# A change to a kernel

A Trainium2 kernel in raw Bass. Each change is traced through the code before it is run; then its result is given, and at the end why.

## The inputs

From the reference program:

~~~python
D_MODEL = 1024
BATCH = 1
SEQ = 2048
DEPTH = 1
D_LRU = D_MODEL // 2
D_CM = D_MODEL - D_LRU
D_MIX = D_LRU + D_CM
LRU_HEADS = 8
LRU_HEAD_DIM = D_LRU // LRU_HEADS
CM_GROUPS = 8
CONV_SHORT = 4
CONV_LONG = 31
LRU_C = 8.0
D_FF = ((8 * D_MODEL + 3 * 256 - 1) // (3 * 256)) * 256
D_IN = 2 * D_LRU + 2 * D_CM
EPS = 1e-6
kernel_name = "hymba_style_rglru_conformer_hybrid"
_drawn_inputs = setup_inputs
def setup_inputs(seed: int = 0) -> dict:
    key = jax.random.key(seed)
    ks = jax.random.split(key, 24)
    f32 = jnp.float32
    def nrm(k, shape, fan_in, scale=1.0):
        return jax.random.normal(k, shape, f32) * (scale * fan_in ** -0.5)
    def gain(k, shape):
        return 1.0 + 0.05 * jax.random.normal(k, shape, f32)
    def bias(k, shape):
        return 0.02 * jax.random.normal(k, shape, f32)
    u = jax.random.uniform(ks[9], (DEPTH, D_LRU), f32, 0.9, 0.999)
    a0 = u ** (1.0 / LRU_C)
    lru_lambda = jnp.log(a0) - jnp.log1p(-a0)
    return {
        "x": jax.random.normal(ks[0], (BATCH, SEQ, D_MODEL), f32),
        "norm_mix": gain(ks[1], (DEPTH, D_MODEL)),
        "w_in": nrm(ks[2], (DEPTH, D_MODEL, D_IN), D_MODEL),
        "conv4_w": nrm(ks[3], (DEPTH, CONV_SHORT, D_LRU), CONV_SHORT),
        "conv4_b": bias(ks[4], (DEPTH, D_LRU)),
        "gate_a_w": nrm(ks[5], (DEPTH, LRU_HEADS, LRU_HEAD_DIM, LRU_HEAD_DIM), LRU_HEAD_DIM),
        "gate_a_b": bias(ks[6], (DEPTH, D_LRU)),
        "gate_x_w": nrm(ks[7], (DEPTH, LRU_HEADS, LRU_HEAD_DIM, LRU_HEAD_DIM), LRU_HEAD_DIM),
        "gate_x_b": bias(ks[8], (DEPTH, D_LRU)),
        "lru_lambda": lru_lambda,
        "dw31_w": nrm(ks[10], (DEPTH, CONV_LONG, D_CM), CONV_LONG),
        "dw31_b": bias(ks[11], (DEPTH, D_CM)),
        "cm_ln_g": gain(ks[12], (DEPTH, D_CM)),
        "cm_ln_b": bias(ks[13], (DEPTH, D_CM)),
        "out_norm_lru": gain(ks[14], (DEPTH, D_LRU)),
        "out_norm_cm": gain(ks[15], (DEPTH, D_CM)),
        "w_out": nrm(ks[16], (DEPTH, D_MIX, D_MODEL), D_MIX, 0.5),
        "norm_ffn": gain(ks[17], (DEPTH, D_MODEL)),
        "w_gate": nrm(ks[18], (DEPTH, D_MODEL, D_FF), D_MODEL),
        "w_up": nrm(ks[19], (DEPTH, D_MODEL, D_FF), D_MODEL),
        "w_down": nrm(ks[20], (DEPTH, D_FF, D_MODEL), D_FF, 0.5),
        "norm_final": gain(ks[21], (D_MODEL,)),
    }
def setup_inputs(seed=0):
    import zlib
    import numpy as np
    out = dict(_drawn_inputs(seed))
    spreads = {}
    factors = {'gate_a_b': 8.0,
     'gate_x_b': 8.0,
     'dw31_b': 4.316,
     'cm_ln_g': 2.988,
     'cm_ln_b': 8.0,
     'out_norm_lru': 4.092,
     'out_norm_cm': 3.473,
     'norm_ffn': 3.088}
    for name, (base, spread) in spreads.items():
        noise = np.random.default_rng([zlib.crc32(name.encode()), seed]).standard_normal(out[name].shape)
        drawn = base * np.exp(spread * noise) if base else spread * noise
        out[name] = __import__('jax').numpy.asarray(drawn.astype(out[name].dtype))
    for name, factor in factors.items():
        out[name] = (out[name] * factor).astype(out[name].dtype)
    return out
~~~

## The kernel

This version passes the check below. Parts that the changes do not touch are left out, as marked.

~~~python
from contextlib import ExitStack
import concourse.bass as bass
from concourse import mybir
ALU = mybir.AluOpType
ACT = mybir.ActivationFunctionType
F32 = mybir.dt.float32
F32R = mybir.dt.float32r
BF16 = mybir.dt.bfloat16
P = 128
TILE = 512
KIB = 1024
EPS = 1e-6
LRU_C = 8.0
SCRATCH = 1024
def hybrid_block(nc, x, norm_mix, w_in, conv4_w, conv4_b, gate_a_w, gate_a_b, gate_x_w, gate_x_b,
                 lru_lambda, dw31_w, dw31_b, cm_ln_g, cm_ln_b, out_norm_lru, out_norm_cm,
                 w_out, norm_ffn, w_gate, w_up, w_down, norm_final, out):
    S, D = x.shape[1], x.shape[2]
    CH = conv4_b.shape[1]
    NJ = CH // P
    KD = D // P
    KH = KD // 2
    F = w_gate.shape[2]
    TAPS4, TAPS31 = conv4_w.shape[1], dw31_w.shape[1]
    HALF = 2 * TILE
    NH = S // HALF
    NS = HALF // TILE
    NT = S // P
    TPH = HALF // P
    UNITS = NH * NJ
    PPAIRS = 2 * UNITS
    FI = F // P // 2
# ... lines 33 to 43 left out
    R_DW, R_DWB = 0, TAPS31
    R_C4 = R_DWB + 1
    R_C4B = R_C4 + TAPS4
    R_BA, R_BX, R_LAM, R_LNG, R_LNB, R_ONL, R_ONC = range(R_C4B + 1, R_C4B + 8)
    NR = R_ONC + 1
# ... lines 49 to 54 left out
    with ExitStack() as ctx:
        base = (nc.sbuf_base + 63) // 64 * 64
        def at(name, shape, dt, offset):
            return nc.alloc_sbuf_tensor_at(name, shape, dt, offset=base + offset)
        def sem(name):
            return ctx.enter_context(nc.semaphore(name))
# ... lines 61 to 68 left out
        b_hi = [at(f"b_hi{s}", [P, 3, KH, P], F32R, o * KIB) for s, o in enumerate((192, 144))]
        b_lo = [at(f"b_lo{s}", [P, 3, KH, P], F32R, o * KIB) for s, o in enumerate((198, 150))]
        t_hi = [at(f"t_hi{s}", [P, 4, KH, P], F32R, o * KIB) for s, o in enumerate((0, 168))]
        t_lo = [at(f"t_lo{s}", [P, 4, KH, P], F32R, o * KIB) for s, o in enumerate((8, 176))]
        t_sum = [at(f"t_sum{s}", [P, 4, KH, P], F32, o * KIB) for s, o in enumerate((8, 176))]
# ... lines 74 to 79 left out
        f_raw = [at(f"f_raw{s}", [P, 2, HALF], F32, o * KIB) for s, o in enumerate((136, 160))]
        f_hi = [at(f"f_hi{s}", [P, 2, HALF], F32R, o * KIB) for s, o in enumerate((120, 32, 16))]
        f_lo = [at(f"f_lo{s}", [P, 2, HALF], F32R, o * KIB) for s, o in enumerate((64, 80, 96))]
        wd_raw = [at(f"wd_raw{s}", [P, 2, 2, TILE], F32, o * KIB) for s, o in enumerate((184, 192))]
        wd_hi = [at(f"wd_hi{s}", [P, 2, TILE], F32R, o * KIB) for s, o in enumerate((128, 40, 24))]
        wd_lo = [at(f"wd_lo{s}", [P, 2, TILE], F32R, o * KIB) for s, o in enumerate((72, 88, 104))]
        x2_at = (0, 4, 8, 12, 48, 52, 112, 116, 144, 148, 152, 156, 168, 172, 176, 180)
        x2 = [at(f"x2_{t}", [P, D], F32, o * KIB) for t, o in enumerate(x2_at)]
        gfin = at("gfin", [P, D], F32, 200 * KIB)
        junk2 = at("junk2", [P, D], BF16, 214 * KIB)
        w_hi = [at(f"w_hi{s}", [P, 2, KD, P], F32R, (64 + 16 * s) * KIB) for s in range(2)]
        w_lo = [at(f"w_lo{s}", [P, 2, KD, P], F32R, (72 + 16 * s) * KIB) for s in range(2)]
# ... lines 92 to 94 left out
        c_lo = at("c_lo", [P, HALF], F32R, 116 * KIB)
        prod = [at(f"prod{n}", [P, HALF], F32, o * KIB) for n, o in enumerate((180, 112))]
        gw_hi = at("gw_hi", [P, NJ, 2, P], F32R, 120 * KIB)
        gw_lo = at("gw_lo", [P, NJ, 2, P], F32R, 124 * KIB)
        w_raw = [at(f"w_raw{s}", [P, 2, KD, P], F32, o * KIB) for s, o in enumerate((128, 136, 200, 208))]
        h2t = [at(f"h2t{s}", [P, KD, P], F32, (136 + 4 * s) * KIB) for s in range(2)]
        uw = at("uw", [P, HALF], F32, 144 * KIB)
        su = at("su", [P, HALF], F32, 148 * KIB)
        ib = at("ib", [P, HALF], F32, 152 * KIB)
        sg = at("sg", [P, HALF], F32, 156 * KIB)
        dst = [at(f"dst{s}", [P, HALF], F32, (160 + 4 * s) * KIB) for s in range(2)]
        y_raw = [at(f"y_raw{n}", [P, KD, P], F32, o * KIB) for n, o in enumerate((90, 112, 144, 148, 156))]
        y_hi = [at(f"y_hi{n}", [P, KD, P], F32R, o * KIB) for n, o in enumerate((104, 120, 152, 160, 164))]
        y_lo = [at(f"y_lo{n}", [P, KD, P], F32R, o * KIB) for n, o in enumerate((96, 124, 156, 164, 180))]
        xt = [at(f"xt{s}", [P, D], F32, o * KIB) for s, o in enumerate((168, 172, 176, 160, 164))]
# ... lines 110 to 115 stand in the diff
        ny = [at(f"ny{m}", [P, NJ, TILE], F32, o * KIB) for m, o in enumerate((200, 72, 152, 72))]
        nsq = [at(f"nsq{m}", [P, NJ, TILE], F32, o * KIB) for m, o in enumerate((208, 80, 160, 80))]
        g_row = at("g_row", [P, D], F32, 204 * KIB)
        hn = [at(f"hn{s}", [P, D], F32, (208 + 4 * s) * KIB) for s in range(2)]
        junk = at("junk", [P, D], BF16, 216 * KIB)
        o = 218 * KIB
        def small(name, n, dt=F32):
            nonlocal o
            t = at(name, [P, n], dt, o)
            o += (4 * n + 31) // 32 * 32
            return t
        ident = small("ident", P)
        mean_w = small("mean_w", P)
        par = small("par", NJ * NR)
        rate = small("rate", NJ)
        rate2 = small("rate2", NJ)
        sp = [small(f"sp{n}", NJ) for n in range(4)]
        ssq = small("ssq", NT)
        rstd = small("rstd", NT)
        rms = small("rms", 2 * NT)
# ... lines 136 to 141 stand in the diff
        par_rows = hn[0]
        DOWN_ORDER = (5, 2, 3, 4, 1, 6, 7)
        WD = {1: ((0, 0), (1, 1), ALU.add), 2: ((0, 0),), 3: ((0, 1), (1, 1), ALU.subtract),
              4: ((1, 0), (0, 0), ALU.subtract), 5: ((1, 1),), 6: ((0, 0), (0, 1), ALU.add), 7: ((1, 0), (1, 1), ALU.add)}
        PLUS, MINUS = ALU.add, ALU.subtract
        TO = {1: ((0, 0, PLUS), (1, 1, PLUS)), 2: ((1, 0, PLUS), (1, 1, MINUS)), 3: ((0, 1, PLUS), (1, 1, PLUS)),
              4: ((0, 0, PLUS), (1, 0, PLUS)), 5: ((0, 0, MINUS), (0, 1, PLUS)), 6: ((1, 1, PLUS),), 7: ((0, 0, PLUS),)}
        CHUNKS = ((0, 2), (2, 4), (4, 5), (5, 7), (7, 9), (9, 11))
        assert CHUNKS[-1][1] == FI
        SPP = len(CHUNKS)
        STEPS = [(p, k) for p in range(7) for k in range(SPP)]
# ... lines 153 to 168 left out
        def col(j, r):
            return par[:, j * NR + r:j * NR + r + 1]
        ps = [ctx.enter_context(nc.psum_tensor(f"ps{b}", [P, TILE], F32)) for b in range(4)]
        acc = ctx.enter_context(nc.psum_tensor("acc", [P, HALF], F32))
        ps += [acc[:, 0:TILE], acc[:, TILE:HALF]]
        ps += [ctx.enter_context(nc.psum_tensor(f"ps{b}", [P, TILE], F32)) for b in (6, 7)]
        ps = [b[:, :] for b in ps]
# ... lines 176 to 183 left out
        s_dve = sem("dve_step")
# ... lines 185 to 205 left out
        s_glu = sem("glu_done")
        s_conv31 = sem("conv31_done")
# ... lines 208 to 218 left out
        s_dst = [sem(f"d_stored{s}") for s in range(2)]
# ... lines 220 to 238 left out
        s_yhi = sem("y_hi_ready")
# ... lines 240 to 271 left out
        s_dld = [sem(f"down_operands_loaded{n}") for n in range(2)]
        s_dhi = sem("down_hi_ready")
        s_dlo = sem("down_lo_ready")
        s_down = sem("down_done")
        s_downf = sem("down_read")
        s_x2ld = [sem(f"x2_loaded{r}") for r in range(2)]
        s_fsq = sem("final_row_ready")
        s_ost = sem("out_stored")
        MH = 2 * FI
# ... lines 281 to 293 stand in the diff
        TURN_FIRST = {(1, 0, 0): 0, (1, 0, 4): 1, (1, 1, 0): 2, (1, 1, 4): 3}
        TURN_REST_FIRST = {(0, 0, 0): 4, (0, 0, 3): 5, (0, 0, 6): 6, (0, 1, 1): 7}
        TURN_REST = {(0, 0, 1): 4, (0, 0, 5): 5, (0, 1, 1): 6, (0, 1, 5): 7}
        GATES_REST = (0, 0, 5)
        NORM_BETWEEN = (0, 1, 2)
        LOAD_AT, SUM_AT = 9, (11, 12)
        A_LO_POOL = {(0, 0): 1, (0, 1): 2, (0, 6): 3}
        A_LO_DVE = {(0, 2): 1, (0, 3): 2, (0, 4): 3, (0, 5): 4}
# ... lines 302 to 311 left out
        def aux_x(g):
            return g if g < TPH else g + NS * (NJ - 1)
        def aux_g(u, st):
            return (TPH if u < NJ - 1 else NT) + NS * u + st
        FOLDS = [(0, "mean"), (0, "lru"), (0, "var"), (1, "var"), (1, "cm")]
        FOLDS += [(2, "mean"), (2, "var"), (2, "lru"), (3, "mean"), (2, "cm"), (3, "var"), (3, "lru"), (3, "cm")]
        def folded(m, what):
            return 2 * (FOLDS.index((m, what)) + 1)
        def yb(w):
            return w % 2 + 2 * (w // TPH) if w else 4
        AUX_USES = NT + NS * UNITS
# ... lines 323 to 326 left out
        def w_out_gain(k):
            return col(k % NJ, R_ONL if k < NJ else R_ONC)
        block = ctx.enter_context(nc.Block())
        @block.sync
        def _(sp_):
# ... lines 332 to 346 left out
            def store_d(u):
                h, j = divmod(u, NJ)
                sp_.wait_ge(s_conv31, u + 1)
                sp_.dma_start(d_scr[j, :, h * HALF:(h + 1) * HALF], dst[u % 2][:, :]).then_inc(s_dst[u % 2], 16)
# ... lines 351 to 382 left out
            def units_stored(n):
                for s in range(2):
                    sp_.wait_ge(s_dst[s], 16 * n // 2)
# ... lines 386 to 397 left out
            def load_y(w):
# ... lines 399 to 407 left out
                sp_.dma_start(y_raw[yb(w)][:, NJ:KD], d_scr[:, :, cols].rearrange("j p s -> p j s")).then_inc(s_yl[w % 2], 16)
# ... lines 409 to 434 left out
            for u in range(UNITS):
# ... lines 436 to 440 left out
                elif u == UNITS - 1:
# ... lines 442 to 447 left out
                    sp_.wait_ge(s_glu, (NS + 1) * UNITS)
# ... lines 449 to 531 left out
            def store_operand(m, h, i, at_step):
                step = FI * h + at_step
                source, done = {3: (gt[:, 0, 0:TILE], (s_fm, 3 * step + 1)), 4: (gt[:, 1, TILE:HALF], (s_fm, 3 * step + 3)),
# ... lines 535 to 537 left out
                sp_.wait_ge(*done)
# ... lines 539 to 629 left out
        def _(pool):
# ... lines 631 to 637 left out
            g.memset(glu[0][:, 0:PAD31], 0.0).then_inc(s_init, 1)
            g.memset(glu[1][:, 0:PAD31], 0.0).then_inc(s_init, 1)
# ... lines 640 to 642 left out
            def split_lo(q):
                pool.wait_ge(s_whi, q + 1)
                g.tensor_tensor(w_lo[q % 2][:, :, :, :], w_raw[q % 2][:, :, :, :], f32(w_hi[q % 2][:, :, :, :]),
                                ALU.subtract).then_inc(s_wlo, 1)
            def output(u):
                pool.wait_ge(s_h, u + 1)
                g.tensor_tensor(gel[u % 2][:, :], gel[u % 2][:, :], cv[u % 2][:, :], ALU.mult).then_inc(s_fin, 1)
            pool.wait_ge(s_whi, 1)
            for e in range(2):
                for c in (slice(0, KH), slice(KH, KD)):
                    ins = g.tensor_tensor(w_lo[0][:, e, c], w_raw[0][:, e, c], f32(w_hi[0][:, e, c]), ALU.subtract)
            ins.then_inc(s_wlo, 1)
            split_lo(1)
            def gated(u):
                h, j = divmod(u, NJ)
                s = u % 2
                for st in range(NS):
# ... lines 660 to 662 left out
                    g.tensor_tensor(t, t, sg[:, st * TILE:(st + 1) * TILE], ALU.mult).then_inc(s_glu, 1)
                halo = gh[:, j * PAD31:(j + 1) * PAD31]
                if h == 0:
                    pool.wait_ge(s_glu, (NS + 1) * u + NS)
                    g.tensor_copy(halo, glu[s][:, HALF:HALF + PAD31]).then_inc(s_glu, 1)
                else:
                    pool.wait_ge(s_conv31, u - 1)
                    g.tensor_copy(glu[s][:, 0:PAD31], halo).then_inc(s_glu, 1)
            def gated_input(u):
                pool.wait_ge(s_ir, NS * (u + 1))
                pool.wait_ge(s_clo, u + 1)
                g.tensor_tensor(cv[u % 2][:, :], cv[u % 2][:, :], ib[:, :], ALU.mult).then_inc(s_ic, 1)
            def decay(u):
                pool.wait_ge(s_te, 2 * (u + 1))
                g.tensor_tensor(uw[:, :], uw[:, :], su[:, :], ALU.mult).then_inc(s_p, 1)
            def decay_square(u):
                pool.wait_ge(s_two, u + 1)
                g.tensor_tensor(su[:, :], su[:, :], uw[:, :], ALU.mult).then_inc(s_q, 1)
            def short_sums(u):
# ... lines 682 to 684 left out
                g.tensor_tensor(c[:, :], c[:, :], prod[0][:, :], ALU.add).then_inc(s_cadd, 1)
                pool.wait_ge(s_cadd, 2 * u + 1)
                pool.wait_ge(s_prod, 3 * u + 2)
                g.tensor_tensor(c[:, :], c[:, :], prod[1][:, :], ALU.add).then_inc(s_cadd, 1)
                pool.wait_ge(s_cadd, 2 * u + 2)
                pool.wait_ge(s_prod, 3 * u + 3)
                g.tensor_tensor(c[:, :], c[:, :], prod[0][:, :], ALU.add).then_inc(s_conv4, 1)
            def scan_input(u):
                pool.wait_ge(s_root, u + 1)
                pool.wait_ge(s_ic, u + 1)
                g.tensor_tensor(su[:, :], su[:, :], cv[u % 2][:, :], ALU.mult).then_inc(s_sic, 1)
            def fold(m, what):
                into = ny[m] if what == "lru" else nsq[m]
# ... lines 698 to 700 left out
                g.tensor_tensor(into[:, 0:2], source[:, 0:2], source[:, 2:4], ALU.add).then_inc(s_fold, 1)
                pool.wait_ge(s_fold, folded(m, what) - 1)
                g.tensor_tensor(into[:, 0], into[:, 0], into[:, 1], ALU.add).then_inc(s_fold, 1)
            def y_lo_part(w):
# ... lines 705 to 710 left out
                else:
                    g.tensor_tensor(y_lo[yb(w)][:, :, :], y_raw[yb(w)][:, :, :], f32(y_hi[yb(w)][:, :, :]),
                                    ALU.subtract).then_inc(s_ylo, 1)
            gated(0)
            for u in range(UNITS):
# ... lines 716 to 730 left out
                if u < UNITS - 1:
                    pool.wait_ge(s_chi, u + 1)
                    g.tensor_tensor(c_lo[:, :], cv[u % 2][:, :], f32(c_hi[:, :]), ALU.subtract).then_inc(s_clo, 1)
# ... lines 734 to 784 left out
            def hidden(m, i, n):
# ... lines 786 to 789 left out
                g.tensor_tensor(tile, tile, source[:, :], ALU.mult).then_inc(s_fm, 1)
            def quad_sums(k, part):
                pool.wait_ge(s_qld, 64 * (k + 1))
                for n, (into, x1, op, x2_, waits) in enumerate(((3, 2, ALU.add, 3, 0), (2, 0, ALU.subtract, 2, 1),
# ... lines 794 to 798 left out
                    g.tensor_tensor(quad[:, into], quad[:, x1], quad[:, x2_], op).then_inc(s_qs, 1)
# ... lines 800 to 860 left out
        def _(act):
            a = nc.scalar
            steps = [0]
            def step(ins):
                steps[0] += 1
                ins.then_inc(s_act, 1)
                act.wait_ge(s_act, steps[0])
# ... lines 868 to 872 left out
            def x_std(g):
                act.wait_ge(*x_loaded(g))
                step(a.activation(junk[:, :], xt[xb(g)][:, :], ACT.Square, accum_out=ssq[:, g:g + 1]))
                a.activation(rstd[:, g:g + 1], ssq[:, g:g + 1], ACT.Sqrt, bias=eps[:, 0:1], scale=1.0 / D).then_inc(s_std, 1)
            def x_hi(g):
                i = g % TPH
                for b in range(2):
# ... lines 880 to 884 left out
                    a.copy(h_hi[:, 4 * b:4 * b + 4, i * P:(i + 1) * P],
                           ps[6 + b].rearrange("p (k s) -> p k s", k=4)).then_inc(s_hhi, 1)
# ... lines 887 to 892 left out
            def norm_std(m, bank):
                act.wait_ge(s_var, m + 1)
                a.activation(nrs[m][:, :], ps[bank], ACT.Sqrt, bias=eps[:, 0:1]).then_inc(s_nstd, 1)
            def norm_rms_lru(m, bank):
                act.wait_ge(s_rm2, m + 1)
                a.activation(rms[:, 8 * m:8 * m + 8:2], ps[bank][:, 0:4], ACT.Sqrt, bias=eps[:, 0:1]).then_inc(s_rsty, 1)
            def norm_rms_cm(m, bank):
                act.wait_ge(s_rm1, m + 1)
                a.activation(rms[:, 8 * m + 1:8 * m + 8:2], ps[bank][:, 0:4], ACT.Sqrt, bias=eps[:, 0:1]).then_inc(s_rsts, 1)
# ... lines 902 to 912 left out
            def evacuate(u, st, first):
                s = u % 2
                cols = slice(st * TILE, (st + 1) * TILE)
                done = 2 * u + (1 if first else 2)
                act.wait_ge(s_pair[2 * st], done)
                if first:
                    if st == 0 and u >= 2:
                        act.wait_ge(s_conv31, u - 1)
                        act.wait_ge(s_glu, (NS + 1) * (u - 1))
                    a.copy(glu[s][:, PAD31 + st * TILE:PAD31 + (st + 1) * TILE], ps[2 * st]).then_inc(s_free[2 * st], 1)
                else:
                    if st == 0 and u >= 1:
                        act.wait_ge(s_prod, (TAPS4 - 1) * u)
                    a.copy(xl[:, PAD4 + st * TILE:PAD4 + (st + 1) * TILE], ps[2 * st]).then_inc(s_free[2 * st], 1)
# ... lines 927 to 931 left out
                act.wait_ge(s_pair[2 * st + 1], done)
                if first:
                    if u >= 1:
                        act.wait_ge(s_glu, (NS + 1) * (u - 1) + st + 1)
                    a.activation(sg[:, cols], ps[2 * st + 1], ACT.Sigmoid).then_inc(s_free[2 * st + 1], 1)
                else:
                    if st == 0 and u >= 2:
                        act.wait_ge(s_yst[s], 16 * (u // 2))
                    a.activation(gel[s][:, cols], ps[2 * st + 1], ACT.Gelu_apprx_tanh).then_inc(s_free[2 * st + 1], 1)
# ... lines 941 to 953 left out
            def short_product(u, k):
# ... lines 955 to 959 left out
                if k == 2 and u >= 1:
                    act.wait_ge(s_aux_done[1], aux_g(u - 1, NS - 1) + 1)
# ... lines 962 to 965 left out
            def gates(u, tiles=range(NS)):
                j = u % NJ
                for st in tiles:
# ... lines 969 to 972 left out
                    a.activation(uw[:, cols], ps[6], ACT.Sigmoid, bias=col(j, R_BA)).then_inc(s_rr, 1)
# ... lines 974 to 976 left out
                    a.activation(ib[:, cols], ps[7], ACT.Sigmoid, bias=col(j, R_BX)).then_inc(s_ir, 1)
            def gate_functions(u):
                j = u % NJ
                act.wait_ge(s_rr, NS * (u + 1))
# ... lines 981 to 984 left out
                a.activation(uw[:, :], uw[:, :], ACT.Identity, bias=1.0).then_inc(s_te, 1)
            def two_minus(u):
                act.wait_ge(s_p, u + 1)
                a.activation(su[:, :], uw[:, :], ACT.Identity, scale=-1.0, bias=two[:, 0:1]).then_inc(s_two, 1)
            def root(u):
                act.wait_ge(s_q, u + 1)
                a.activation(su[:, :], su[:, :], ACT.Sqrt).then_inc(s_root, 1)
                a.activation(uw[:, :], uw[:, :], ACT.Identity, scale=-1.0, bias=1.0).then_inc(s_a, 1)
            def w_out_hi(n):
# ... lines 994 to 996 left out
                for e in range(2):
                    ins = a.activation(wo_hi[:, 2 * n + e], w_raw[n][:, e].rearrange("p k c -> p (k c)"),
                                       ACT.Copy, scale=w_out_gain(2 * n + e))
                ins.then_inc(s_whi, 1)
            def c_split(u):
                act.wait_ge(s_conv4, u + 1)
                if u >= 1:
                    act.wait_ge(s_aux_done[1], aux_g(u - 1, NS - 1) + 1)
# ... lines 1005 to 1021 left out
            for u in range(UNITS):
# ... lines 1023 to 1064 left out
                if u == N0:
                    squares_lru(0)
                    squares_cm(0)
                if u == N0 + 1:
                    norm_std(0, 7)
                    norm_rms_lru(0, 6)
                if u == N0 + 2:
                    norm_rms_cm(0, 6)
            def y_split(w):
                act.wait_ge(s_yl[w % 2], 32 * (w // 2 + 1))
                if w >= 3:
                    act.wait_ge(s_out[3], w - 1)
                if w in DIRECT:
                    act.wait_ge(s_ysw, 2 * NJ)
                    cols = slice((w - DIRECT[0]) * P, (w - DIRECT[0] + 1) * P)
                    a.copy(y_hi[yb(w)][:, 0:NJ], y_raw[yb(w)][:, 0:NJ])
                    a.copy(y_hi[yb(w)][:, NJ:KD], nd[1][:, :, cols]).then_inc(s_yhi, 1)
                else:
                    a.copy(y_hi[yb(w)][:, :, :], y_raw[yb(w)][:, :, :]).then_inc(s_yhi, 1)
            act.wait_ge(s_dst[1], 16 * (UNITS // 2 - 1))
            y_split(0)
            w_out_hi(1)
            w_out_hi(2)
            gates(UNITS - 1, range(1))
            w_out_hi(3)
            gates(UNITS - 1, range(1, NS))
            gate_functions(UNITS - 1)
            y_split(1)
            squares_lru(1)
            squares_cm(1)
            act.wait_ge(s_fin, UNITS - 1)
            y_split(2)
# ... lines 1097 to 1100 left out
            def h2_copy(w):
# ... lines 1102 to 1105 left out
                for b in range(2):
                    act.wait_ge(s_tr[b], w + 1)
                    a.copy(h2t[w % 2][:, 4 * b:4 * b + 4], ps[6 + b].rearrange("p (k s) -> p k s", k=4)
                           ).then_inc(s_h2c, 1)
            def row_std(w):
                act.wait_ge(s_outf[3], w + 1)
                step(a.activation(junk[:, :], row[w % 4][:, :], ACT.Square, accum_out=ssq[:, w:w + 1]))
                a.activation(rstd[:, w:w + 1], ssq[:, w:w + 1], ACT.Sqrt, bias=eps[:, 0:1], scale=1.0 / D
# ... lines 1114 to 1283 left out
            a.activation(rms[:, 0:1], ssq[:, 0:1], ACT.Identity, bias=eps[:, 0:1], scale=1.0 / D).then_inc(s_std2, 1)
# ... lines 1285 to 1293 left out
        def _(dve):
            v = nc.vector
            steps = [0]
            def step(ins):
                steps[0] += 1
                ins.then_inc(s_dve, 1)
                dve.wait_ge(s_dve, steps[0])
            def x_norm(g):
                dve.wait_ge(s_std, g + 1)
                step(v.reciprocal(rstd[:, g:g + 1], rstd[:, g:g + 1]))
                if g == 0:
                    dve.wait_ge(s_gmix, 16)
                v.scalar_tensor_tensor(out=xt[xb(g)][:, :], in0=xt[xb(g)][:, :], scalar=rstd[:, g:g + 1],
                                       in1=g_row[:, :], op0=ALU.mult, op1=ALU.mult).then_inc(s_xn, 1)
            def x_lo(g):
                i = g % TPH
                for b in range(2):
                    dve.wait_ge(s_hhi, 2 * g + b + 1)
                    cols = slice(i * P, (i + 1) * P)
                    v.tensor_tensor(h_lo[:, 4 * b:4 * b + 4, cols], ps[6 + b].rearrange("p (k s) -> p k s", k=4),
                                    f32(h_hi[:, 4 * b:4 * b + 4, cols]), ALU.subtract).then_inc(s_hlo, 1)
            def parameters():
                dve.wait_ge(s_part, 1)
                v.tensor_copy(par[:, :], ps[3][:, 0:NJ * NR]).then_inc(s_parc, 1)
            def decay_input():
                dve.wait_ge(s_parc, 1)
                lam = par[:, R_LAM:NJ * NR:NR]
                step(v.tensor_scalar(sp[1][:, :], lam, -1.0, None, ALU.mult))
                v.tensor_tensor(sp[0][:, :], lam, sp[1][:, :], ALU.min).then_inc(s_parc, 1)
            def decay_rate():
                lam = par[:, R_LAM:NJ * NR:NR]
                e, z, z2, poly = sp[1], sp[0], sp[2], sp[3]
                dve.wait_ge(s_rate, 1)
                step(v.tensor_scalar(z[:, :], e[:, :], 2.0, None, ALU.add))
                step(v.reciprocal(z[:, :], z[:, :]))
                step(v.tensor_tensor(z[:, :], z[:, :], e[:, :], ALU.mult))
                step(v.tensor_tensor(z2[:, :], z[:, :], z[:, :], ALU.mult))
                top = 10
                step(v.tensor_scalar(poly[:, :], z2[:, :], 1.0 / (2 * top + 1), 1.0 / (2 * top - 1), ALU.mult, ALU.add))
                for n in range(top - 2, -1, -1):
                    step(v.tensor_tensor(poly[:, :], poly[:, :], z2[:, :], ALU.mult))
                    step(v.tensor_scalar(poly[:, :], poly[:, :], 1.0 / (2 * n + 1), None, ALU.add))
                step(v.tensor_tensor(poly[:, :], poly[:, :], z[:, :], ALU.mult))
                step(v.tensor_scalar(z2[:, :], lam, -1.0, 0.0, ALU.mult, ALU.max))
                step(v.scalar_tensor_tensor(out=poly[:, :], in0=poly[:, :], scalar=2.0, in1=z2[:, :],
                                            op0=ALU.mult, op1=ALU.add))
                v.tensor_scalar(rate[:, :], poly[:, :], LRU_C / 2, None, ALU.mult).then_inc(s_rate, 1)
                v.tensor_scalar(rate2[:, :], poly[:, :], -LRU_C, None, ALU.mult).then_inc(s_rate, 1)
            def gate_weights_lo():
# ... lines 1343 to 1348 stand in the diff
            x_lo(1)
            for g in range(3, TPH):
                x_norm(g)
                x_lo(g - 1)
                if g == 6:
                    parameters()
# ... lines 1355 to 1360 stand in the diff
                v.tensor_tensor(nd[m][:, :, :], nd[m][:, :, :], ps[bank][:, None, :].broadcast_to([P, NJ, TILE]),
                                ALU.subtract).then_inc(s_dc, 1)
            def norm_scale(m):
                dve.wait_ge(s_nstd, m + 1)
                step(v.reciprocal(nrs[m][:, :], nrs[m][:, :]))
                dve.wait_ge(s_sq, m + 1)
                v.tensor_tensor(nd[m][:, :, :], nd[m][:, :, :], nrs[m][:, None, :].broadcast_to([P, NJ, TILE]),
                                ALU.mult).then_inc(s_dn, 1)
            def norm_rms(m):
                dve.wait_ge(s_rsty, m + 1)
                dve.wait_ge(s_rsts, m + 1)
                v.reciprocal(rms[:, 8 * m:8 * m + 8], rms[:, 8 * m:8 * m + 8]).then_inc(s_rms, 1)
            def scan(u):
                h, j = divmod(u, NJ)
                s = u % 2
                dve.wait_ge(s_sic, u + 1)
                dve.wait_ge(s_a, u + 1)
                if u == NJ:
                    dve.wait_ge(s_hl, NJ)
                v.tensor_tensor_scan(cv[s][:, :], uw[:, :], su[:, :], 0.0 if h == 0 else hl[:, j:j + 1],
                                     ALU.mult, ALU.add).then_inc(s_h, 1)
                if h == 0:
                    dve.wait_ge(s_h, u + 1)
                    v.tensor_copy(hl[:, j:j + 1], cv[s][:, HALF - 1:HALF]).then_inc(s_hl, 1)
            def w_out_lo(n):
                dve.wait_ge(s_whi, PPAIRS + n + 1)
                for e in range(2):
                    k = 2 * n + e
                    ins = v.scalar_tensor_tensor(out=wo_lo[:, k], in0=w_raw[n][:, e].rearrange("p k c -> p (k c)"),
                                                 scalar=w_out_gain(k), in1=f32(wo_hi[:, k]),
                                                 op0=ALU.mult, op1=ALU.subtract)
                ins.then_inc(s_wlo, 1)
            def add_row(w, between=None):
                if w == 4:
                    norm_rms(1)
                if w % 4 == 0:
                    dve.wait_ge(s_rms, w // 4 + 1)
                dve.wait_ge(s_xr[w % 4], 16 * (w // 4 + 1 + (w % 4 >= 2)))
                line = row[w % 4]
                for group in range(2):
                    if group and between:
                        between()
                    for dh in range(2):
                        e = 2 * group + dh
                        cols = slice(dh * TILE, (dh + 1) * TILE)
                        dve.wait_ge(s_out[e], w + 1)
                        if group:
                            dve.wait_ge(s_outf[dh], w + 1)
                        v.scalar_tensor_tensor(out=line[:, cols], in0=ps[e],
                                               scalar=rms[:, 2 * w + group:2 * w + group + 1],
                                               in1=line[:, cols], op0=ALU.mult, op1=ALU.add).then_inc(s_outf[e], 1)
            def short_taps(u):
                c = cv[u % 2]
                dve.wait_ge(s_tap0, u + 1)
                for k in range(1, TAPS4):
                    ins = v.scalar_tensor_tensor(out=c[:, :], in0=xl[:, k:k + HALF], scalar=col(u % NJ, R_C4 + k),
                                                 in1=c[:, :], op0=ALU.mult, op1=ALU.add)
                    if k < TAPS4 - 1:
                        step(ins)
                ins.then_inc(s_conv4, 1)
# ... lines 1421 to 1476 stand in the diff
            def a_low(h, n):
                dve.wait_ge(s_ahi, 7 * h + n + 1)
                v.tensor_tensor(a_lo[n][:, :, :], a_raw[n][:, :, :], f32(a_hi[n][:, :, :]), ALU.subtract
                                ).then_inc(s_alo_dve, 1)
            def first_half_sum(n):
                into, x1, op, x2_ = ((2, 5, ALU.add, 6), (5, 1, ALU.subtract, 5), (3, 2, ALU.subtract, 1),
                                     (4, 0, ALU.subtract, 3))[n]
                if n == 0:
# ... lines 1485 to 1487 left out
                v.tensor_tensor(a_raw[into][:, :, :], a_raw[x1][:, :, :], a_raw[x2_][:, :, :], op
                                ).then_inc(s_sum0, 1)
            def weight_sum(m, b, n, loaded=None):
                t, raw = t_sum[b], m_raw[b]
                into = t[:, (0, 2, 1, 3)[n]]
# ... lines 1493 to 1498 left out
                v.tensor_tensor(into, in0, in1, ALU.subtract).then_inc(s_t, 1)
# ... lines 1500 to 1503 left out
            def row_scaled(w):
                dve.wait_ge(s_std2, w + 1)
                step(v.reciprocal(rstd[:, w:w + 1], rstd[:, w:w + 1]))
# ... lines 1507 to 1512 left out
                v.scalar_tensor_tensor(out=hn[w % 2][:, :], in0=row[w % 4][:, :], scalar=rstd[:, w:w + 1],
                                       in1=g_row[:, :], op0=ALU.mult, op1=ALU.mult).then_inc(s_hn, 1)
# ... lines 1515 to 1540 left out
            def sum11(m, i, b, first=False):
# ... lines 1542 to 1547 left out
                v.tensor_tensor(y2s[:, :] if b else gt[:, 0, 0:TILE], y2s[:, :], BANK_X[b], ALU.add).then_inc(s_c, 1)
            def sum12(m, i, b, first=False):
# ... lines 1550 to 1553 left out
                v.tensor_tensor(u2s[:, :] if b else gt[:, 1, 0:TILE], u2s[:, :], ps[0], ALU.add).then_inc(s_c, 1)
# ... lines 1555 to 1563 left out
            def hidden21(i):
# ... lines 1565 to 1567 left out
                v.tensor_tensor(tile, tile, BANK_X[1], ALU.mult).then_inc(s_f21, 1)
            def f_sum6(i, first=False):
# ... lines 1570 to 1573 left out
                v.tensor_tensor(fs[:, 3], gt[:, 0, TILE:HALF], gt[:, 0, 0:TILE], ALU.subtract).then_inc(s_fsd, 1)
            def f_sum(n, i, first=False):
                into, c, st, op = ((0, 1, 1, ALU.add), (1, 1, 0, ALU.add), (2, 1, 1, ALU.subtract))[n]
# ... lines 1577 to 1580 left out
                v.tensor_tensor(fs[:, into], one, gt[:, c, st * TILE:(st + 1) * TILE], op).then_inc(s_fsp, 1)
            def f_sum2(i, first=False):
# ... lines 1583 to 1585 left out
                v.tensor_tensor(fs[:, 4], gt[:, 0, TILE:HALF], gt[:, 1, TILE:HALF], ALU.add).then_inc(s_fsd, 1)
# ... lines 1587 to 1648 left out
            DOWN = (2, 3, 6, 7, 4, 5, 0, 1)
# ... lines 1650 to 1656 left out
            def down_sums(p, e):
# ... lines 1658 to 1661 left out
                for n, (r, dh, op) in enumerate(TO[m]):
                    tile = x2[row_tile(e, r)][:, dh * TILE:(dh + 1) * TILE]
                    ins = v.tensor_tensor(tile, tile, ps[DOWN[e]], op)
                ins.then_inc(s_downf, 1)
            def final_row(e, r):
# ... lines 1667 to 1672 left out
                v.scalar_tensor_tensor(out=tile[:, :], in0=tile[:, :], scalar=rstd[:, n:n + 1], in1=gfin[:, :],
                                       op0=ALU.mult, op1=ALU.mult).then_inc(s_fsq, 1)
# ... lines 1675 to 1686 left out
            v.tensor_tensor(last_row[:, TILE:D], last_row[:, TILE:D], gfin[:, TILE:D], ALU.mult).then_inc(s_fsq, 1)
# ... lines 1688 to 1694 left out
            v.scalar_tensor_tensor(out=last_row[:, 0:TILE], in0=last_row[:, 0:TILE], scalar=rstd[:, NT - 1:NT],
                                   in1=gfin[:, 0:TILE], op0=ALU.mult, op1=ALU.mult).then_inc(s_fsq, 1)
        @block.tensor
        def _(pe):
            def product(bank, lhs, rhs, chunks, start=True, stop=True, before=None, more=False):
                for n, c in enumerate(chunks):
                    if before:
                        before(c)
                    first, last = start and n == 0, stop and n == len(chunks) - 1
# ... lines 1704 to 1707 left out
            def pair(whi, wlo, hhi, hlo, used, tile_ready=None, turn=None):
                for st in range(NS):
# ... lines 1710 to 1712 left out
                    for e in range(2):
                        if used is not None:
                            pe.wait_ge(s_free[2 * st + e], used)
                        product(ps[2 * st + e],
                                (lambda k: whi[:, e, k], lambda k: wlo[:, e, k]),
                                (lambda k: hhi[:, k, cols], lambda k: hlo[:, k, cols]),
                                range(KD), before=turn and (lambda k: turn(st, e, k))).then_inc(s_pair[2 * st + e], 1)
# ... lines 1720 to 1742 left out
            def norm_rows(m, what, bank, done):
# ... lines 1744 to 1746 left out
                mm.then_inc(done, 1)
            def norm_columns(m, what, bank, done):
# ... lines 1749 to 1753 left out
                mm.then_inc(done, 1)
# ... lines 1755 to 1769 left out
            def project(q):
# ... lines 1771 to 1776 left out
                def turn(st, e, k):
                    if q % 2 == 1 and q > 1 and (st, e, k) == GATES_REST:
                        gates_tile(q // 2 - 1, 1)
                    if q in (2 * N0 + 2, 2 * N0 + 4) and (st, e, k) == NORM_BETWEEN:
                        pe.wait_ge(s_rr, NS * (q // 2 - 1))
                        pe.wait_ge(s_ir, NS * (q // 2 - 1))
# ... lines 1783 to 1818 left out
            pe.wait_ge(s_rr, NS * (UNITS - 1))
# ... lines 1820 to 1838 left out
            def norm_sums(w):
                if w == 4:
                    pe.wait_ge(s_conv31, UNITS)
# ... lines 1842 to 1846 left out
            def norm_steps(w):
                for m, first in NORM_STEP.items():
                    if w - first == 1:
                        pe.wait_ge(*((s_conv31, UNITS) if m == 2 else (s_rsty, m)))
# ... lines 1851 to 1938 left out
            DOWN = (2, 3, 6, 7, 4, 5, 0, 1)
# ... lines 1940 to 1960 left out
            last = len(STEPS) - 1
            for j in (last - 1, last):
                pe.wait_ge(s_dlo, 2 * j + 2)
            for e in range(NB):
# ... lines 1965 to 1967 left out
                down_product(last, e, False, True).then_inc(s_down, 1)
# ... lines 1969 to 1986 left out
~~~

## The check

Each version is built for the chip and then run in the instruction-level simulator with its race detector on. The run must end, and the outputs must be finite and agree with the reference within bounds. A version can fail by a data race, a semaphore race, a deadlock, NaN or inf, wrong values, a read of memory that it has not written, or a refusal by the build. The simulator fills memory that was never written with NaN and refuses most reads of bytes that still belong to an earlier tile.

## Change 1, to the kernel above

~~~diff
--- before.py
+++ after.py
@@ -110,6 +110,7 @@
         gw_raw = at("gw_raw", [P, NJ, 2, P], F32, 180 * KIB)
         xl = at("xl", [P, HALF + 32], F32, 184 * KIB)
         glu = [at(f"glu{s}", [P, HALF + 32], F32, 184 * KIB + 4224 * (1 + s)) for s in range(2)]
+        xs = at("xs", [P, TILE + 16], F32, 197 * KIB)
         row = [at(f"row{n}", [P, D], F32, (168 + 4 * n) * KIB) for n in range(4)]
         nd = [at(f"nd{m}", [P, NJ, TILE], F32, o * KIB) for m, o in enumerate((168, 64, 144, 64))]
         nrs = [at(f"nrs{m}", [P, TILE], F32, o * KIB) for m, o in enumerate((176, 88, 94, 88))]
@@ -136,6 +137,8 @@
         xh = small("xh", NJ * PAD4)
         gh = small("gh", NJ * PAD31)
         hl = small("hl", NJ)
+        pair_w = small("pair_w", NJ * (TAPS31 // 2 + 1))
+        odd_halo = small("odd_halo", NJ)
         eps = small("eps", 1)
         two = small("two", 1)
         assert base + o <= nc.sbuf_usable_end, (base, o)
@@ -281,13 +284,16 @@
         MATS = NH * MH
         QUADS = (1, 3, 5, 7)
         N0 = NJ + 1
-        SCAN_AT, CENTRE_AT, LATE_AT = 22, 16, 27
-        W_OUT_AT = (11, 12, 13, 14)
-        CENTRE_AT_LAST, ROW_AT = 15, (17, 23)
+        EVENS = TAPS31 // 2 + 1
+        SUMS_AT, SPLIT_AT = 8, EVENS
+        CONV_END = EVENS + 1 + EVENS // 2
+        SCAN_AT, CENTRE_AT, LATE_AT = CONV_END, 16, CONV_END
+        W_OUT_AT = (17, 18, 20, 21)
+        CENTRE_AT_LAST, ROW_AT = 21, (23, CONV_END)
         X_NORM_AT = (7, 8, 9, 10, 12, 13, 14, 15)
         X_LO_AT = (9, 10, 11, 12, 14, 15, 16, 17)
-        SHORT_AT, C_LOW_AT = 11, 12
-        SCAN_AT_LAST = 12
+        SHORT_AT, C_LOW_AT = 16, 18
+        SCAN_AT_LAST = 19
         NORM_STEP = {2: 3, 3: 5}
         DIRECT = (TPH // 2, TPH // 2 + 1)
         TURNED = {3: (0, 1), 4: (2, 3)}
@@ -1343,6 +1349,13 @@
                 dve.wait_ge(s_gws, 1)
                 v.tensor_tensor(gw_lo[:, :, :, :], gw_raw[:, :, :, :], f32(gw_hi[:, :, :, :]), ALU.subtract
                                 ).then_inc(s_gws, 1)
+            def pair_weights():
+                taps = par[:, :].rearrange("p (j r) -> p j r", r=NR)
+                pairs = pair_w[:, :].rearrange("p (j k) -> p j k", k=EVENS)
+                step(v.memset(odd_halo[:, :], 0.0))
+                step(v.tensor_copy(pairs[:, :, 0:1], taps[:, :, R_DW:R_DW + 1]))
+                step(v.tensor_tensor(pairs[:, :, 1:EVENS], taps[:, :, R_DW + 2:R_DW + TAPS31:2],
+                                     taps[:, :, R_DW + 1:R_DW + TAPS31 - 1:2], ALU.add))
             for g in range(3):
                 x_norm(g)
             x_lo(0)
@@ -1355,6 +1368,7 @@
             x_lo(TPH - 1)
             decay_input()
             decay_rate()
+            pair_weights()
             gate_weights_lo()
             def norm_centre(m, bank):
                 dve.wait_ge(s_mean, m + 1)
@@ -1421,56 +1435,95 @@
             def c_low(u):
                 dve.wait_ge(s_chi, u + 1)
                 v.tensor_tensor(c_lo[:, :], cv[u % 2][:, :], f32(c_hi[:, :]), ALU.subtract).then_inc(s_clo, 1)
+            def beside(u, place):
+                if u == NJ - 1:
+                    for g in range(TPH):
+                        if place == X_NORM_AT[g]:
+                            x_norm(TPH + g)
+                        if place == X_LO_AT[g]:
+                            x_lo(TPH + g)
+                if place == CENTRE_AT and u == N0:
+                    norm_centre(0, 6)
+                if u == UNITS - 1 and place == SHORT_AT:
+                    short_taps(u)
+                if u == UNITS - 1 and place == C_LOW_AT:
+                    c_low(u)
+                if u >= 1 and place == (SCAN_AT_LAST if u == UNITS - 1 else SCAN_AT):
+                    scan(u - 1)
+                if u == UNITS - 1 and place == ROW_AT[0]:
+                    norm_rms(0)
+                    add_row(0)
+                if u == UNITS - 1 and place == ROW_AT[1]:
+                    add_row(1)
+                if u == UNITS - 1 and place == CENTRE_AT_LAST:
+                    norm_centre(1, 3)
+                if u == UNITS - 1 and place in W_OUT_AT:
+                    w_out_lo(W_OUT_AT.index(place))
+                if u == N0 + 1 and place == LATE_AT:
+                    norm_scale(0)
             def conv31(u):
-                j = u % NJ
-                t = glu[u % 2]
-                last = 0
-                for k in range(TAPS31):
-                    place = k
-                    if u == NJ - 1:
-                        for g in range(TPH):
-                            if place == X_NORM_AT[g]:
-                                x_norm(TPH + g)
-                            if place == X_LO_AT[g]:
-                                x_lo(TPH + g)
-                    if place == CENTRE_AT and u == N0:
-                        norm_centre(0, 6)
-                    if u == UNITS - 1 and place == SHORT_AT:
-                        short_taps(u)
-                    if u == UNITS - 1 and place == C_LOW_AT:
-                        c_low(u)
-                    if u >= 1 and place == (SCAN_AT_LAST if u == UNITS - 1 else SCAN_AT):
-                        scan(u - 1)
-                    if u == UNITS - 1 and place == ROW_AT[0]:
-                        norm_rms(0)
-                        add_row(0)
-                    if u == UNITS - 1 and place == ROW_AT[1]:
-                        add_row(1)
-                    if u == UNITS - 1 and place == CENTRE_AT_LAST:
-                        norm_centre(1, 3)
-                    if u == UNITS - 1 and place in W_OUT_AT:
-                        w_out_lo(W_OUT_AT.index(place))
-                    if place == LATE_AT:
-                        if u == N0 + 1:
-                            norm_scale(0)
-                    if k == 0:
-                        dve.wait_ge(s_glu, (NS + 1) * (u + 1))
-                        if u >= 1:
-                            dve.wait_ge(s_conv31, u)
-                        ins = v.tensor_scalar(acc[:, :], t[:, 0:HALF], col(j, R_DW), col(j, R_DWB), ALU.mult, ALU.add)
+                h, j = divmod(u, NJ)
+                t, d = glu[u % 2], dst[u % 2]
+                even, odd = ps[4], ps[5]
+                bias = col(j, R_DWB)
+                done = {}
+                def counted(name, ins):
+                    steps[0] += 1
+                    done[name] = steps[0]
+                    ins.then_inc(s_dve, 1)
+                dve.wait_ge(s_glu, (NS + 1) * (u + 1))
+                if u >= 1:
+                    dve.wait_ge(s_conv31, u)
+                for n in range(EVENS):
+                    beside(u, n)
+                    k = 2 * n
+                    if n == SUMS_AT:
+                        counted("sums", v.tensor_tensor(xs[:, 0:TILE + EVENS - 1], t[:, 0:HALF + TAPS31 - 1:2],
+                                                        t[:, 1:HALF + TAPS31 - 1:2], ALU.add))
+                    if n == 0:
+                        counted("even", v.tensor_scalar(even, t[:, 0:HALF:2], col(j, R_DW), None, ALU.mult))
+                        counted("odd", v.tensor_scalar(odd, t[:, 2:2 + HALF:2], col(j, R_DW + 1), None, ALU.mult))
+                        continue
+                    dve.wait_ge(s_dve, done["even"])
+                    counted("even", v.scalar_tensor_tensor(out=even, in0=t[:, k:k + HALF:2], scalar=col(j, R_DW + k),
+                                                           in1=even, op0=ALU.mult, op1=ALU.add))
+                    if k + 1 < TAPS31:
+                        dve.wait_ge(s_dve, done["odd"])
+                        into = d[:, 1:HALF:2] if k + 2 == TAPS31 - 1 else odd
+                        if into is not odd and u >= 2:
+                            dve.wait_ge(s_dst[u % 2], 16 * (u // 2))
+                        counted("odd", v.scalar_tensor_tensor(out=into, in0=t[:, k + 2:k + 2 + HALF:2],
+                                                              scalar=col(j, R_DW + k + 1), in1=odd,
+                                                              op0=ALU.mult, op1=ALU.add))
+                beside(u, SPLIT_AT)
+                dve.wait_ge(s_dve, done["even"])
+                v.scalar_tensor_tensor(out=d[:, 2:HALF:2], in0=even[:, 1:TILE], scalar=bias, in1=d[:, 1:HALF - 1:2],
+                                       op0=ALU.add, op1=ALU.add)
+                counted("first", v.scalar_tensor_tensor(out=d[:, 0:1], in0=even[:, 0:1], scalar=bias,
+                                                        in1=odd_halo[:, j:j + 1], op0=ALU.add, op1=ALU.add))
+                dve.wait_ge(s_dve, done["first"])
+                if h == 0:
+                    v.tensor_copy(odd_halo[:, j:j + 1], d[:, HALF - 1:HALF])
+                counted("both", v.scalar_tensor_tensor(out=even, in0=even, scalar=bias, in1=d[:, 1:HALF:2],
+                                                       op0=ALU.subtract, op1=ALU.add))
+                weight = lambda k: pair_w[:, j * EVENS + k:j * EVENS + k + 1]
+                for n in range(EVENS // 2):
+                    beside(u, EVENS + 1 + n)
+                    k = 2 * n
+                    dve.wait_ge(s_dve, done["even" if n else "both"])
+                    counted("even", v.scalar_tensor_tensor(out=even, in0=xs[:, k:k + TILE], scalar=weight(k), in1=even,
+                                                           op0=ALU.mult, op1=ALU.add if n else ALU.subtract))
+                    if n == 0:
+                        counted("odd", v.tensor_scalar(odd, xs[:, 1:1 + TILE], weight(1), None, ALU.mult))
                     else:
-                        dve.wait_ge(s_dve, last)
-                        if k == TAPS31 - 1 and u >= 2:
-                            dve.wait_ge(s_dst[u % 2], 16 * (u // 2))
-                        into = dst[u % 2] if k == TAPS31 - 1 else acc
-                        ins = v.scalar_tensor_tensor(out=into[:, :], in0=t[:, k:k + HALF], scalar=col(j, R_DW + k),
-                                                     in1=acc[:, :], op0=ALU.mult, op1=ALU.add)
-                    if k == TAPS31 - 1:
-                        ins.then_inc(s_conv31, 1)
-                    else:
-                        steps[0] += 1
-                        last = steps[0]
-                        ins.then_inc(s_dve, 1)
+                        dve.wait_ge(s_dve, done["odd"])
+                        counted("odd", v.scalar_tensor_tensor(out=d[:, 1:HALF:2] if k + 2 == EVENS else odd,
+                                                              in0=xs[:, k + 1:k + 1 + TILE],
+                                                              scalar=weight(k + 1), in1=odd,
+                                                              op0=ALU.mult, op1=ALU.add))
+                dve.wait_ge(s_dve, done["odd"])
+                v.tensor_tensor(d[:, 1:HALF:2], even, d[:, 1:HALF:2], ALU.add).then_inc(s_conv31, 1)
+                beside(u, CONV_END)
             for u in range(UNITS):
                 conv31(u)
             scan(UNITS - 1)
~~~

### Trace

1. The diff, hunk by hunk.
   - Adds `xs`, [128, 528] F32 at 197 KiB.
   - Adds small tiles `pair_w` (64 floats) and `odd_halo` (4 floats).
   - Changes the schedule constants. `EVENS` = 16, `SPLIT_AT` = 16, `CONV_END` = 16+1+8 = 25, and the places for scan, row, w_out, short taps and c_low move.
   - Adds `pair_weights()`, called after `decay_rate()`.
   - Moves the interleaved work into `beside(u, place)`.
   - Replaces the 31-tap chain on `acc` by two chains on `ps[4]` and `ps[5]`, then a second pass over `xs`. It touches `dst`, `s_dve`, `s_dst` and `s_conv31`.

2. `xs` space. `glu[1]` starts at 188416 + 8448 = 196864 and ends at 201088. `xs` starts at 197·1024 = 201728 and takes 2112 bytes, ending at 203840. `ny[0]` and `w_raw[2]` start at 204800. Among the printed names that share these addresses, `b_hi0`, `b_lo0` and `wd_raw` belong to the FFN phase. No printed convolution-phase tile overlaps.

3. Small tiles. They grow by 256 + 32 bytes. NR is 44, so `par` takes 704 bytes. The visible smalls, from `ident` through `two`, come to 2176 + 928 = 3104 bytes above 218 KiB, about 221.03 KiB before `base`. The growth is small, and the assert still covers it.

4. `pair_weights`. `taps[:, :, 2:31:2]` gives 15 columns and `taps[:, :, 1:30:2]` gives 15, which matches `pairs[:, :, 1:16]`. So g0 = w0 and g_n = w[2n] + w[2n-1]. `par` is written by `parameters()`, and `decay_input` waits `s_parc` before this point. Each instruction is a `step`, so the writes land before conv31 reads them. Closed.

5. Do all places occur? The first loop gives 0..15, `SPLIT_AT` gives 16, the second loop gives 17..24, and the last call gives 25. `X_NORM_AT` reaches 15, `X_LO_AT` reaches 17, `SHORT_AT` is 16, `W_OUT_AT` is 17, 18, 20, 21, scan is 19 or 25, and rows are 23 and 25. Each is met once.

6. Can the moved order deadlock? In the last unit, `w_out_lo(1)` now precedes `scan(6)`. It waits on `w_out_hi(1)`, which ScalarE issues before its `gates(UNITS - 1...)` calls. Those printed lines need no scan of unit 6. In other units scan(u-1) runs after the `s_conv31` increment of u, while unit u's inputs come from `gated(u)`, whose printed waits are `s_glu` and `s_conv31, u - 1`. No cycle appears in the printed lines. Some Pool order is left out.

7. Same-engine ordering. For n=1, `dve.wait_ge(s_dve, done["even"])` and the matching odd wait guard each chain. At n=8 `xs` is written. The previous unit's reads of `xs` were completed by the `s_conv31, u` wait. "both" is counted later than "sums", and the first read of `xs` waits for "both". At n=14, k=28, `into` is `d[:, 1:HALF:2]`, preceded by the `s_dst` wait from u=2 on. The n=15 even is counted after it, so the wait at the split covers it.

8. Uncounted instructions. The split write of `d[:, 2:HALF:2]` carries no increment. Its successor "first" does, and ScalarE and VectorE queues are strict FIFO by the Trainium skill's PSUM page. That alone is not taken as visibility, and the VectorE page warns that its DRAIN is no fence. No later VectorE instruction in the unit reads those even columns. The store waits `s_conv31`, a much later increment after several counted waits. The halo copy reads `d[:, HALF-1]`, which is overwritten only after many waited instructions. No failure is established here.

9. PSUM legality. The Trainium skill's PSUM page allows at most one PSUM tensor input per VectorE instruction. `in0=even, in1=d` has one and `in0=t, in1=odd` has one. The final `tensor_tensor(d, even, d)` has one. Outputs are fp32. The strides are legal, and each half is 512 columns, one bank.

10. Bounds. The last even read is `t[:, 30:1054:2]`. The last odd read, k=28, is `t[:, 30:1054:2]`. `xs` writes 512 + 15 = 527 elements from 0:1054:2 and 1:1054:2, both 527 long. The last `xs` read is 15:527. In bounds and written.

11. Does the algebra give the convolution? The old code has y[s] = b + Σ w[k]·t[s+k]. Let e[m] = t[2m] and o[m] = t[2m+1]. Then
   - y[2m] = b + Σ w[2n] e[m+n] + Σ w[2n+1] o[m+n].
   - y[2m+1] = b + Σ w[2n] o[m+n] + Σ w[2n+1] e[m+n+1].
   
   The even bank holds E[m] = Σ w[2n] e[m+n], which is right.

12. The odd bank starts with `t[:, 2:2 + HALF:2]` times `R_DW + 1` and goes on with `t[:, k + 2:k + 2 + HALF:2]` times w[k+1]. So Q[m] = Σ w[2n+1] e[m+n+1], made of even samples only. The split then sets `d[:, 2:HALF:2]` = E[m] + b + Q[m-1] = b + Σ w[2n] e[m+n] + Σ w[2n+1] e[m+n].

13. By hand at s=2, first taps: the code gives w0·t[2] + w1·t[2], while the old line `t[:, k:k + HALF]` gives w0·t[2] + w1·t[3]. A middle tap, k=14: w15 takes t[16] where t[17] is needed. Last, k=28: w29 takes t[30] where t[31] is needed.

14. Could the second pass show that e is intended? Σ g_n xs[m+n] = E[m] + Σ w[2n] o[m+n] + Σ w[2n+1] e[m+n+1] + Σ w[2n+1] o[m+n+1]. The first three parts are E[m] and y[2m+1] - b. The remainder is Σ w[2n+1] o[m+n+1], which is the odd-tap part of y[2m+2]. "both" forms E - b + Q, and the first even step subtracts it. Removing the remainder therefore needs Q[m] built from o[m+n+1] = t[2m+2n+3]. With e instead, odd outputs keep Σ w[2n+1](o - e)[m+n+1] as an error. Both output phases are wrong, and no later line compensates.

15. The halo. For h=0, Q[-1] covers only zero padding t[1..29], so 0 is right for it. For h=1 the stored Q[511] carries the same misaligned samples. Its indexing matches the same scheme and does not repair it.

16. Size of the error. `glu` is a product of projected random rows, so adjacent samples are not close. Fifteen of 31 taps with scale 31^-0.5 read the wrong sample, giving an error comparable to the signal. LayerNorm and the `cm_ln_g` gain carry it into the mix at full scale.

17. Weighing. Ordering, space, bounds and operand legality hold in the printed lines. The misaligned odd chain acts on every schedule and yields finite numbers. The forecast is a run that ends with outputs out of bounds of the reference.

Verdict before the run: it gives wrong values (chance of passing: 3 in 100).

### Result

The version failed with a data race.

~~~text
RaceCondition: Single-core race (core 0)
WRITE(y_hi4_161) without proper synchronization with prior op READ(dst1_151) which is DVE instruction #516, but this WRITE is only synchronized with DVE instructions through #515.
Prior Instruction I-4713 : DVE TensorScalarPtr wait:S[dve_step]>=429 out=[dt.float32@dst1_151_set+2:[[1024, 128], [2, 511]]] in=[dt.float32@acc_set+1:[[1024, 128], [1, 511]], dt.float32@par_203_set+163:[[176, 128], [1, 1]], dt.float32@dst1_151_set+1:[[1024, 128], [2, 511]]] op0=AluOpType.add reverse0=False op1=AluOpType.add reverse1=False apply_transpose=False is_tensor_scalar_addr=False is_scalar_tensor_tensor=True is_tensor_tensor_scan=False negate_second_output=False 
Current Instruction I-2804 : ACT TensorCopy wait:S[y_loaded0]>=32 out=[dt.float32r@y_hi4_161_set:[[1024, 128], [1, 1024]]] in=[dt.float32@y_raw4_156_set:[[1024, 128], [1, 1024]]]  update:S[y_hi_ready]++1
~~~

## Trying a fix

The message sets the ACT write of `y_hi4` in `y_split(0)` against DVE #516. Its wait, `dve_step` 429, is 397 counts before unit 7 plus 32 taps and sums, so #516 is unit 7's split, reading `dst1`. Both tiles start at 164 KiB. The old chain wrote `dst[1]` only at tap 30, after `add_row(0)`. Change 1 stages Q there from n=14, while of the stores from `dst[1]` the wait before `y_split(0)` reaches only unit 5's. Delaying `y_split(0)` to the unit's end would deadlock: `w_out_lo(1)` needs Act's later `w_out_hi(1)`. So `y_hi4` needs other bytes: `dst[0]`'s 160 KiB, free once unit 6 is stored, `s_dst[0]` at 64. Separately, trace steps 12 to 14 hold: the odd chain must start at `t[3]` and read from `k + 3`.

~~~diff
--- before.py
+++ after.py
@@ -105,5 +105,5 @@
         dst = [at(f"dst{s}", [P, HALF], F32, (160 + 4 * s) * KIB) for s in range(2)]
         y_raw = [at(f"y_raw{n}", [P, KD, P], F32, o * KIB) for n, o in enumerate((90, 112, 144, 148, 156))]
-        y_hi = [at(f"y_hi{n}", [P, KD, P], F32R, o * KIB) for n, o in enumerate((104, 120, 152, 160, 164))]
+        y_hi = [at(f"y_hi{n}", [P, KD, P], F32R, o * KIB) for n, o in enumerate((104, 120, 152, 160, 160))]
         y_lo = [at(f"y_lo{n}", [P, KD, P], F32R, o * KIB) for n, o in enumerate((96, 124, 156, 164, 180))]
         xt = [at(f"xt{s}", [P, D], F32, o * KIB) for s, o in enumerate((168, 172, 176, 160, 164))]
@@ -1088,5 +1088,5 @@
                 else:
                     a.copy(y_hi[yb(w)][:, :, :], y_raw[yb(w)][:, :, :]).then_inc(s_yhi, 1)
-            act.wait_ge(s_dst[1], 16 * (UNITS // 2 - 1))
+            act.wait_ge(s_dst[0], 16 * (UNITS // 2))
             y_split(0)
             w_out_hi(1)
@@ -1483,5 +1483,5 @@
                     if n == 0:
                         counted("even", v.tensor_scalar(even, t[:, 0:HALF:2], col(j, R_DW), None, ALU.mult))
-                        counted("odd", v.tensor_scalar(odd, t[:, 2:2 + HALF:2], col(j, R_DW + 1), None, ALU.mult))
+                        counted("odd", v.tensor_scalar(odd, t[:, 3:3 + HALF:2], col(j, R_DW + 1), None, ALU.mult))
                         continue
                     dve.wait_ge(s_dve, done["even"])
@@ -1493,5 +1493,5 @@
                         if into is not odd and u >= 2:
                             dve.wait_ge(s_dst[u % 2], 16 * (u // 2))
-                        counted("odd", v.scalar_tensor_tensor(out=into, in0=t[:, k + 2:k + 2 + HALF:2],
+                        counted("odd", v.scalar_tensor_tensor(out=into, in0=t[:, k + 3:k + 3 + HALF:2],
                                                               scalar=col(j, R_DW + k + 1), in1=odd,
                                                               op0=ALU.mult, op1=ALU.add))
~~~

Unit 7 then owns `dst[1]` alone, and `y_hi4` follows the last store from `dst[0]`. `y_hi3` shares 160 KiB only from row 9, after a wait on `s_out[3]`. The odd taps end at `t[1053]`, inside the written columns, and the slice stop 1055 is within 1056. The main risk is a left-out Sync order that places unit 6's store behind work needing `y_split(0)`, which would deadlock. A further reuse of 160 KiB is less likely. A pass is expected. Chance of passing: 77 in 100.

The patched version passed the check.

The pass confirms that new bytes for `y_hi4` end the reported race and that the outputs agree with the reference; it was not run on a chip. The patch cures the fault. It gives up only the start of `y_split(0)`, and of the ScalarE work behind it, before unit 6's store has completed. Staging unit 7's Q in `dst[0]`, once unit 6 is stored, and storing from there in `store_d` might be another place; that was not run. The relocation and the odd-chain hunks ran together, so neither is proven alone.

## Why change 1 failed

The deciding rule, that accesses by two engines to the same bytes, at least one of them a write, need a semaphore between them, comes from the Trainium skill's overview. Before the change, `add_row`'s waits on `s_out` proved that TensorE had finished with the copy before VectorE wrote its tile. Once VectorE writes there earlier, ScalarE's copy overwrites Q or the finished even outputs, on a chip too.

The second rule is that the shared term must take the odd samples: even outputs use it directly, and the second pass subtracts it.

The trace in hindsight. Step 8 treated the store as the only outside user of `dst`: "The store waits `s_conv31`". Step 2 searched for overlaps only with `xs`. No step asked which tiles share 160 to 168 KiB now that `d` lives from n=14. The printed `y_hi` offsets, `yb` and the ScalarE wait of 48 show the collision. Step 17's "Ordering, space, bounds and operand legality hold" was therefore false.

The misaligned odd chain in steps 12 to 14 is a real second fault by the algebra, and the patched version mends it. That the misalignment alone gives wrong values was not run: the race came first, and the patch mended both at once. Step 15's padding for the failing indices lies in t[0..28], not t[1..29]; both are zero.

To carry over. When a change turns a buffer that was written only at the end into scratch used earlier, list every tile at the same address and check that each one's wait covers the new first write and all reads.
